# A change to a kernel

A Trainium2 kernel in raw Bass. Each change is traced through the code before it is run; then its result is given, and at the end why.

## The inputs

From the reference program:

~~~python
D_MODEL = 1024
BATCH = 1
SEQ = 1024
DEPTH = 1
DEC_BATCH = 8
DEC_SEQ = 4
PAST_LEN = 2048
PAGE_SIZE = 128
N_HEADS = 8
QK_NOPE = 64
QK_ROPE = 32
V_HEAD = 64
Q_RANK = 384
KV_RANK = 256
CONV_CH = 512
CONV_WIDTH = 31
D_ATT = N_HEADS * V_HEAD
D_MIX = D_ATT + CONV_CH
D_IN = Q_RANK + KV_RANK + QK_ROPE + 2 * CONV_CH
D_FF = 2816
PLE_DIM = 256
ROPE_BASE = 10000.0
EPS = 1e-6
Q_BLOCK = 128
SCALE = (QK_NOPE + QK_ROPE) ** -0.5
NEG_INF = -1e30
kernel_name = 'hymba_mla_conformer_macaron_ple_step'
~~~

The reference program's inputs, by name, type and shape:

~~~text
x_prompt: float32 [1, 1024, 1024]
x_sample: float32 [8, 4, 1024]
cache_ckv: float32 [1, 160, 128, 256]
cache_kpe: float32 [1, 160, 128, 32]
state_conv: float32 [1, 8, 30, 512]
page_table: int32 [8, 16]
p_prompt: float32 [1, 1, 1024, 256]
p_sample: float32 [1, 8, 4, 256]
g_ff1: float32 [1, 1024]
w1_gate: float32 [1, 1024, 2816]
w1_up: float32 [1, 1024, 2816]
w1_down: float32 [1, 2816, 1024]
g_mix: float32 [1, 1024]
w_in: float32 [1, 1024, 1696]
g_q: float32 [1, 384]
w_q_up: float32 [1, 384, 8, 96]
g_kv: float32 [1, 256]
w_uk: float32 [1, 256, 8, 64]
w_uv: float32 [1, 256, 8, 64]
conv_w: float32 [1, 31, 512]
conv_b: float32 [1, 512]
g_cn: float32 [1, 512]
b_cn: float32 [1, 512]
w_o: float32 [1, 1024, 1024]
g_ff2: float32 [1, 1024]
w2_gate: float32 [1, 1024, 2816]
w2_up: float32 [1, 1024, 2816]
w2_down: float32 [1, 2816, 1024]
g_ple: float32 [1, 1024]
w_pg: float32 [1, 1024, 1024]
b_pg: float32 [1, 1024]
w_pp: float32 [1, 256, 1024]
g_final: float32 [1024]
~~~

## The kernel

This version passes the check below. Parts that the changes do not touch are left out, as marked.

~~~python
from collections import namedtuple
from contextlib import ExitStack
import concourse.bass as bass
from concourse import mybir
P = 128
D_MODEL, SEQ, DEC_B, DEC_T = 1024, 1024, 8, 4
ROWS = SEQ + DEC_B * DEC_T
NRB = 3
RB = ROWS // NRB
KC = D_MODEL // P
D_FF = 2816
GROUPS = D_FF // (2 * P)
# ... lines 13 to 39 left out
SUMMED = ("T3", "T1", "T2", "T4")
T_USED = ("T2", "T3", "T1", "T4")
# ... lines 42 to 44 left out
FF_PROD = 2 * PROD0 + 2 * PROD * (GROUPS - 1)
FF_READ = 12 * GROUPS
FF_TAKE = FF_SCALED = 6 * (GROUPS - 1)
FF_SUMS = 10 * (GROUPS - 1)
FF_BLOCKS = 8 + 20 * (GROUPS - 1) + 4
PHASES = 2 + 3 * (GROUPS - 1) + 1
# ... lines 51 to 72 left out
Y_WIN = Y_FF1 + DOWN * GROUPS + 1
WIN_ORDER = [(j, r) for r in range(NRB) for j in range(6)]
for after, item in (((1, 0), "n1"), ((0, 1), "n2"), ((1, 2), "l0"), ((4, 2), "l1")):
# ... lines 76 to 83 left out
Y_PLE = Y_FF2 + DOWN * GROUPS + NRB
# ... lines 85 to 95 left out
def count(i, per, n):
    return n if i is None else per * i + n
At = namedtuple("At", "f i g prod read take sums m slot phase")
def gate_at(f, i, g):
    if g == 0:
        return At(f, i, GROUPS * f, FF_PROD * f, FF_READ * f, 0, 0, FF_BLOCKS * f, 0, PHASES * f)
    e = g - 1
    return At(f, i, GROUPS * f + g, FF_PROD * f + 2 * PROD0 + 2 * PROD * e, FF_READ * f + 12 * g, FF_TAKE * f + 6 * e,
# ... lines 104 to 109 left out
def down_at(f, i, g):
    b = gate_at(f, i, g + 1)
    if g == GROUPS - 1:
# ... lines 113 to 118 left out
def sample_slots():
    slots = []
    for g in range(2):
# ... lines 122 to 124 left out
        slots += [[("V", g, TILES - 1), ("U", g, 0)], [("W", g, 0)], [("O", g, 0)]]
# ... lines 126 to 152 left out
def program(nc, wstream, ffw, pairw, wpe_d, wn_d, ukT_d, xT, hist, gains, trig, ident_d, tri_d, smask_d, cache,
# ... lines 154 to 206 left out
    for name in ("T2", "T3", "T1", "T4"):
# ... lines 208 to 262 left out
    H = sb(zf, "H", [P, 2, ROWS], f32r)
    zi = scope()
    U = sb(zi, "U", [P, 2, ROWS])
    zi.close()
    L = sb(zf, "L", [P, 2, ROWS], f32r)
# ... lines 268 to 324 left out
    hid_high, hid_ready = sem("hid_high"), sem("hid_ready")
    b_made, t_made, x_hi, x_ready = sem("b_made"), sem("t_made"), sem("x_hi"), sem("x_ready")
# ... lines 327 to 359 left out
    def rows(r):
        return slice(r * RB, (r + 1) * RB)
# ... lines 362 to 382 left out
    def _(sp):
# ... lines 384 to 396 left out
        sp.dma_start(smask[:, :, :], smask_d).then_inc(const_in, 16)
        def weights(n):
            sp.dma_start(raw[n % RAW][:, :], wstream[n]).then_inc(raw_in[n % RAW], 16)
        def ffn_stream(f, after):
            blocks = FF_BLOCKS * f
            for phase in (1, 2):
                for x in range(HALVES):
                    sp.wait_ge(blk_ready, blocks + 4 * (phase - 1) + x + 1)
                    half(f, phase, x)
            with sp.Fori(0, GROUPS - 1) as i:
                for step, ready in enumerate(((12, 12, 14, 16), (17, 18, 19, 20), (24, 24, 26, 28))):
                    for x in range(HALVES):
                        sp.wait_ge(blk_ready, 20 * i + (blocks + ready[x]))
                        sp.dma_start(half_raw[x], ffw[3 * HALVES * i + (HALVES * (PHASES * f + 3 + step) + x)])\
                            .then_inc(half_in[x], 16)
            for x in range(RAW):
                sp.wait_ge(blk_ready, blocks + FF_BLOCKS - 2 + 2 * x)
                weights(after + x)
        ffn_stream(0, N_WIN)
        for n in range(N_WIN + RAW, N_WO):
            sp.wait_ge(w_split, n - RAW + 1)
            weights(n)
        sp.wait_ge(h_saved, 16 * NRB)
        sp.dma_start(cs[:, :, :], trig).then_inc(trig_in, 16)
        sp.dma_start(wpe[:, :], wpe_d).then_inc(wprep_in, 16)
        sp.dma_start(wn[:, :], wn_d).then_inc(wprep_in, 16)
        sp.dma_start(ukT[:, :], ukT_d).then_inc(uprep_in, 16)
        sp.wait_ge(pair_ready, T_WIN + 2 * NRB)
        for p in range(2):
            sp.dma_start(pw[p][:, :], pairw[p]).then_inc(pw_in[p], 16)
        sp.dma_start(ptab[:, :], ptab_d).then_inc(ptab_in, 16)
        sp.wait_ge(lat_norm, 2 * NRB)
        sp.dma_start(ckvT, ckv[:, :, :]).then_inc(out_state, 16)
        sp.wait_ge(kpe_ready, 1)
        sp.dma_start(kpeT, kpe[:, :]).then_inc(kpe_out, 16)
        sp.wait_ge(ptab_in, 16)
        for n in range(LOADS):
            if n == 0:
                sp.wait_ge(rope_done, GROUPS4)
            if n == 1:
                sp.wait_ge(proj_ready, Z_PRO)
            for p in (2, 3):
                if n == (4, 12)[p - 2]:
                    sp.wait_ge(proj_ready, (Z_PRO, proj_count(1, Z_PAIR))[p - 2])
                    sp.dma_start(pw[p % 2][:, :], pairw[p]).then_inc(pw_in[p % 2], 16)
            if n == 9:
                sp.wait_ge(hist_in, 16 * CC)
                sp.wait_ge(pair_free, 2 + T_FF2)
                sp.dma_start(convp, vext[:, :, SEQ:SEQ + HIST]).then_inc(out_state, 16)
                for c in range(CC):
                    sp.dma_start(convs[:, c], vs[:, c, :, DEC_T:DEC_T + HIST]).then_inc(out_state, 16)
            if n == 26:
                sp.wait_ge(proj_ready, proj_count(PAIRS - 1, 4))
                sp.dma_start(wuv[:, :, :], wuv_d).then_inc(wuv_in, 16)
            load_tile(sp, n, 0)
        sp.wait_ge(c_used, 2 * TILES)
        sp.wait_ge(q_rope, HEADS)
        def h_reload(r):
            sp.dma_start(h[:, :, rows(r)], hsave[:, :, rows(r)]).then_inc(h_back[r], 16)
        h_reload(0)
        sp.wait_ge(s_ready, UNITS)
        for s in range(RAW):
            sp.dma_start(raw[(N_WO + s) % RAW][:, :], wstream[N_WO + s]).then_inc(raw_in[(N_WO + s) % RAW], 16)
        h_reload(1)
        h_reload(2)
        for n in range(N_WO + RAW, N_PLE):
            sp.wait_ge(w_split, n - RAW + 1)
            weights(n)
        for x in range(HALVES):
            sp.wait_ge(w_split, N_PLE - RAW + x // 2 + 1)
            half(1, 0, x)
        ffn_stream(1, N_PLE)
        for n in range(N_PLE + RAW, N_ALL):
            sp.wait_ge(w_split, n - RAW + 1)
            weights(n)
        for i in (0, 2, 1, 3):
            if i < 2:
                sp.wait_ge(n32_ready, NRB + 1 + i + 1)
            else:
                sp.wait_ge(y_scaled, i)
# ... lines 477 to 486 stand in the diff
        pool.wait_ge(n_ready, 2 * NRB * KC)
        nc.gpsimd.memset(vext[:, :, 0:HIST], 0.0).then_inc(ready0, 1)
        for c in range(CC):
            pool.dma_start(vs[:, c, :, 0:HIST], hist[:, c]).then_inc(hist_in, 16)
        pool.wait_ge(ready0, 3)
        pool.wait_ge(rope_done, GROUPS4)
        def queries(p):
            if p:
                pool.wait_ge(s_ready, 2 * QB * p)
            for hh in range(2):
                hd = 2 * p + hh
                if hd:
                    pool.wait_ge(q_rope, hd)
                nc.gpsimd.tensor_copy(q[NOPE:NOPE + ROPE, hh, :],
                                      qpe[ROPE * (hd % 4):ROPE * (hd % 4 + 1), hd // 4, 0:SEQ]).then_inc(q_rope, 1)
        pool.wait_ge(ptab_in, 16)
        for n in range(LOADS):
            if n % TILES == 1:
                queries(n // TILES)
            if n == 1:
                pool.wait_ge(proj_ready, Z_PRO)
            load_tile(pool, n, 1)
        pool.wait_ge(out_state, 16 * (2 + CC))
        for r in range(NRB):
# ... lines 511 to 516 stand in the diff
        pool.wait_ge(one_free, 4 + Y_PLE + 2)
        nc.gpsimd.tensor_tensor(y_mid, y_mid, rstd[:, 1:2, :].broadcast_to([P, KC, RB]), ALU.mult).then_inc(y_scaled, 1)
        pool.wait_ge(y_scaled, 1)
        pool.dma_start(yT[:, :, rows(1)], y_mid).then_inc(y_out, 16)
        pool.wait_ge(one_free, 4 + Y_PLE + 3)
        for i in (2, 3):
            pool.wait_ge(y_gained, KC + 2 * (i - 1))
            nc.gpsimd.tensor_tensor(y_last[i], y_last[i], rstd[:, NRB - 1:NRB, :].broadcast_to([P, 2, RB]), ALU.mult)\
                .then_inc(y_scaled, 1)
        pool.wait_ge(y_out, 16 * (NRB - 1))
        pool.wait_ge(y_tail, 16 * len(y_last))
        pool.wait_ge(out_state, 16 * (2 + CC))
        pool.wait_ge(kpe_out, 16)
    @block.tensor
    def _(pe):
        def split_product(out, w_h, w_l, x_h, x_l, first, last, onto=False):
            nc.tensor.matmul(out, w_l, x_h, start=first, stop=False, skip_group_check=onto)
            nc.tensor.matmul(out, w_h, x_l, start=False, stop=False, skip_group_check=onto)
            return nc.tensor.matmul(out, w_h, x_h, start=False, stop=last, skip_group_check=onto)
        def contract(out, ring, r, chunks=KC, src=(n_hi, n_lo), cols=0, part=None, norm=None):
            for c in part or range(chunks):
                if norm is not None:
                    pe.wait_ge(n_ready, KC * (NRB * norm + r) + c + 1)
                w = slice(cols + c * P, cols + (c + 1) * P)
                last = split_product(out, whi[ring][:, w], wlo[ring][:, w], src[0][:, c, rows(r)],
                                     src[1][:, c, rows(r)], c == 0, c == chunks - 1)
            return last
        def row_sum(y, wait_sem, wait_val, src):
            pe.wait_ge(wait_sem, wait_val)
            pe.wait_ge(one_free, y + 1)
            nc.tensor.matmul(ps[:, 4 + y % 4, 0:RB], ones[:, :], src, start=True, stop=True).then_inc(one_ready, 1)
        def norm_sum(norm, r, y):
            row_sum(y, sq_summed, NRB * norm + r + 1, red[:, :])
        def ffn(f, y0, norm):
            def product(out, w, x_h, x_l, first, last, onto=False):
                for c in range(KH):
                    ins = split_product(out, bhi[w][:, c * P:(c + 1) * P], blo[w][:, c * P:(c + 1) * P], x_h(c), x_l(c),
                                        first and c == 0, last and c == KH - 1, onto)
                ins.then_inc(prod, 1)
            def plain(out, w, k_half, r, first, last):
                product(out, w, lambda c: n_hi[:, KH * k_half + c, rows(r)], lambda c: n_lo[:, KH * k_half + c, rows(r)],
                        first, last)
            def summed(out, w, name, first):
                pe.wait_ge(x_ready, len(T_USED) * f + T_USED.index(name) + 1)
                product(out, w, lambda c: XH[name][:, c, :], lambda c: XL[name][:, c, :], first, True, not first)
            def plain_unit(a, y=None):
                for r in range(NRB):
                    for fi in range(2):
                        j = 2 * r + fi
                        if y is None:
                            b = bank(j % 4)
                        else:
                            b = bank(4 + (y + j) % 4)
                            if j < 4:
                                pe.wait_ge(one_free, y + j + 1)
                        if j >= 4:
                            pe.wait_ge(dve_read, a.read + j - 3)
                        for x, k_half in ((0, 0), (1, 1)) if fi == 0 else ((2, 1), (3, 0)):
                            pe.wait_ge(blk_ready, a.m + x + 1)
                            w = (a.slot + x) % BLKS
                            for c in range(KH * k_half, KH * (k_half + 1)):
                                if y is None:
                                    pe.wait_ge(n_ready, KC * (NRB * norm + r) + c + 1)
                                ins = split_product(b, bhi[w][:, c % KH * P:(c % KH + 1) * P],
                                                    blo[w][:, c % KH * P:(c % KH + 1) * P], n_hi[:, c, rows(r)],
                                                    n_lo[:, c, rows(r)], x % 2 == 0 and c % KH == 0,
                                                    x % 2 == 1 and c % KH == KH - 1)
                            if r == NRB - 1 or x % 2:
                                ins.then_inc(prod, 1)
                    if y is None and norm == 0:
                        norm_sum(0, r, y0 - NRB + r)
                if y is None and norm:
                    norm_sum(norm, 2, y0 - 1)
            def unit(a, y=None):
                i = a.i
                def free(j):
                    if y is not None:
                        pe.wait_ge(one_free, count(i, DOWN, y + j + 1))
                def block(k):
                    pe.wait_ge(blk_ready, count(i, 20, a.m + k + 1))
                    return (a.slot + k) % BLKS
                def taken(n):
                    pe.wait_ge(act_read, count(i, 6, a.take + n))
                def read(n):
                    pe.wait_ge(dve_read, count(i, 12, a.read + n))
# ... lines 602 to 614 left out
                summed(ba, w, "T2", False)
# ... lines 616 to 620 left out
                summed(ba, w, "T1", False)
                w = block(5)
                taken(3)
                summed(bb, w, "T4", False)
# ... lines 625 to 630 left out
            def down_part(o, r, k, y, slot):
                w = slice(o % 4 * P, (o % 4 + 1) * P)
                b = (slot + 2 * (o // 4) + k) % BLKS
                return split_product(bank(4 + y % 4), bhi[b][:, w], blo[b][:, w], H[:, k, rows(r)], L[:, k, rows(r)],
                                     k == 0, k == 1)
            def down(d, y):
                pe.wait_ge(hid_ready, count(d.i, 3, 3 * (d.g + 1)))
                for half in range(2):
                    pe.wait_ge(blk_ready, count(d.i, 20, d.m + 2 * half + 2))
                    for r in range(NRB):
                        for o in range(4 * half, 4 * half + 4):
                            pe.wait_ge(one_free, count(d.i, DOWN, y + 1))
# ... lines 643 to 645 left out
            def down_last(d, y):
                pe.wait_ge(dve_read, FF_READ * (f + 1))
                pe.wait_ge(blk_ready, d.m + 4)
                for r in range(NRB):
# ... lines 650 to 652 left out
                    pe.wait_ge(hid_ready, 3 * GROUPS * (f + 1) - NRB + r + 1)
# ... lines 654 to 660 left out
            with pe.Fori(0, GROUPS - 1) as i:
# ... lines 662 to 664 left out
            down_last(down_at(f, None, GROUPS - 1), y0 + DOWN * (GROUPS - 1))
# ... lines 666 to 775 left out
        def sample_step(op, g, c):
# ... lines 777 to 822 left out
            if op == "W":
                pe.wait_ge(t_done, T_ORDER.index(("U", g, 0)) + 1)
# ... lines 825 to 970 left out
    def _(act):
# ... lines 972 to 996 left out
        def right_part(f):
            for c in range(KH):
                g0 = (G_FF1, G_FF2)[f] + c
                nc.scalar.activation(XF["T1"][:, c, :], h[:, c, rows(1)], ACT.Copy, scale=gain[:, g0:g0 + 1])\
                    .then_inc(b_made, 1)
        def operand_high(f, name):
            act.wait_ge(t_made, len(SUMMED) * f + SUMMED.index(name) + 1)
            nc.scalar.activation(XH[name][:, :, :], XF[name][:, :, :], ACT.Copy).then_inc(x_hi, 1)
        def consumed(a, n):
            act.wait_ge(prod, count(a.i, 22, a.prod + n))
        def raw_high(a, k, x=None):
            x = k if x is None else x
            act.wait_ge(half_in[x], count(a.i, 48, 16 * (a.phase + 1)))
            nc.scalar.activation(bhi[(a.slot + k) % BLKS][:, :], half_raw[x], ACT.Copy).then_inc(blk_hi, 1)
        def sum_high(a, k):
            act.wait_ge(s_made, count(a.i, 10, a.sums + {2: 3, 3: 4, 4: 5, 6: 3}[k]))
# ... lines 1013 to 1017 left out
        def silu(a, x):
            if a.g % GROUPS == 0 and a.i is None:
                act.wait_ge(dve_read, a.read + x + 1)
                t = TILE0[x]
            else:
                if x in (0, 2, 3):
                    act.wait_ge(q_scaled, count(a.i, 3, a.take // 2 + {0: 1, 2: 2, 3: 3}[x]))
                else:
                    act.wait_ge(dve_read, count(a.i, 12, a.read + x + 1))
                t = TILES7[x]
            nc.scalar.activation(cell(G, t), cell(G, t), ACT.Silu).then_inc(g_silu, 1)
        def hid(b, r):
            if b.g % GROUPS == 0 and b.i is None:
                act.wait_ge(dve_read, b.read + 2 * r + 2)
            elif r == 0:
                act.wait_ge(gated, count(b.i, 3, b.take // 2 - 1 + 3))
            else:
                act.wait_ge(dve_read, count(b.i, 12, b.read + 4 + r))
            nc.scalar.activation(H[:, :, rows(r)], U[:, :, rows(r)], ACT.Copy).then_inc(hid_high, 1)
# ... lines 1037 to 1055 left out
        def group(f, i, g, y0):
# ... lines 1057 to 1059 left out
            after = gate_at(f, i, g + 1) if i is not None or g < GROUPS - 1 else None
# ... lines 1061 to 1087 left out
            act.wait_ge(one_ready, count(i, DOWN, y + DOWN // 2))
            raw_high(b, 1)
            sum_high(b, 2)
            act.wait_ge(one_ready, count(i, DOWN, y + DOWN))
            sum_high(b, 3)
            sum_high(b, 4)
            take(b, 1, ba, U, TILES7[0])
# ... lines 1095 to 1098 left out
            take(b, 5, ba, U, TILES7[3])
            raw_high(b, 7, 3)
            take(b, 6, bb, U, TILES7[2])
            next_blocks(b, after, down_at(f, None, GROUPS - 1) if after is None else None)
        def groups(f, y0):
            with act.Fori(0, GROUPS - 2) as i:
                group(f, i, 1, y0)
            group(f, None, GROUPS - 1, y0)
            b = up_at(f, None, GROUPS - 1)
# ... lines 1108 to 1114 left out
        def first_up(f):
            a, b, after = gate_at(f, None, 0), up_at(f, None, 0), gate_at(f, None, 1)
            operand_high(f, "T3")
            operand_high(f, "T1")
            silu(a, 4)
            silu(a, 5)
            operand_high(f, "T2")
            operand_high(f, "T4")
# ... lines 1123 to 1168 left out
        y = Y_FF1 + DOWN * (GROUPS - 1)
# ... lines 1170 to 1283 left out
        def sample_step(op, g, c):
# ... lines 1285 to 1305 left out
            if op == "U":
# ... lines 1307 to 1432 left out
        y = Y_FF2 + DOWN * (GROUPS - 1)
# ... lines 1434 to 1469 left out
            if i in (15, 19):
                squares(4, (i - 15) // 4, ple_added, i + 1)
            if i == 20:
                for c in range(4):
                    gained(y_mid[:, c, :], c, 1)
                act.wait_ge(sq_summed, 4 * NRB + 2)
                nc.scalar.activation(sq[:, 0:4, :], h[:, 0:4, rows(NRB - 1)], ACT.Square).then_inc(sq_ready, 1)
            if i >= 21:
                last_square(i - 17)
            if i in (17, 21):
                norm_root((i - 17) // 4, Y_PLE + (i - 17) // 4)
            if i == 21:
                for c in range(4, KC):
                    gained(y_mid[:, c, :], c, 1)
            if i >= 22:
                gained(y_last[2][:, i - 22, :], i - 18, NRB - 1)
        last_square(KC - 1)
        gained(y_last[3][:, 0, :], KC - 2, NRB - 1)
        gained(y_last[3][:, 1, :], KC - 1, NRB - 1)
        norm_root(2, Y_PLE + 2)
    @block.vector
    def _(ve):
        step = Tally(ve, dve_step)
        def low(n, ring):
            ve.wait_ge(w_hi, n + 1)
            nc.vector.tensor_tensor(wlo[ring][:, :], raw[n % RAW][:, :], whi[ring][:, :].bitcast(f32), ALU.subtract)\
                .then_inc(w_split, 1)
        def norm_sum(norm, r, y):
            ve.wait_ge(sq_ready, NRB * norm + r + 1)
            if y is not None:
                ve.wait_ge(one_ready, y + 1)
            nc.vector.tensor_tensor(sq[:, 0:4, :], sq[:, 0:4, :], sq[:, 4:8, :], ALU.add).then_inc(sq_half, 1)
            ve.wait_ge(sq_half, 2 * (NRB * norm + r) + 1)
            nc.vector.tensor_tensor(sq[:, 0:2, :], sq[:, 0:2, :], sq[:, 2:4, :], ALU.add).then_inc(sq_half, 1)
            ve.wait_ge(sq_half, 2 * (NRB * norm + r) + 2)
            nc.vector.tensor_tensor(red[:, :], sq[:, 0, :], sq[:, 1, :], ALU.add).then_inc(sq_summed, 1)
        def norm_recip(norm, r):
            ve.wait_ge(root, NRB * norm + r + 1)
            nc.vector.reciprocal(rstd[:, r, :], rstd[:, r, :]).then_inc(one_free, 1)
        def norm_scale(norm, r, y, g0):
            ve.wait_ge(one_free, 4 + y + 1)
            for c in range(KC):
                last = nc.vector.scalar_tensor_tensor(out=n32[:, c, :], in0=h[:, c, rows(r)],
                                                      scalar=gain[:, g0 + c:g0 + c + 1], in1=rstd[:, r, :],
                                                      op0=ALU.mult, op1=ALU.mult)
            last.then_inc(n32_ready, 1)
        def norm_low(r):
            ve.wait_ge(n_high, KC * (NRB + r + 1))
            nc.vector.tensor_tensor(n_lo[:, :, rows(r)], n32[:, :, :], n_hi[:, :, rows(r)].bitcast(f32),
                                    ALU.subtract).then_inc(n_ready, KC)
        def gain_low(norm, r, g0):
            for c in range(KC):
                ve.wait_ge(n_high, KC * (NRB * norm + r) + c + 1)
                nc.vector.scalar_tensor_tensor(out=n_lo[:, c, rows(r)], in0=h[:, c, rows(r)],
                                               scalar=gain[:, g0 + c:g0 + c + 1],
                                               in1=n_hi[:, c, rows(r)].bitcast(f32), op0=ALU.mult,
                                               op1=ALU.subtract).then_inc(n_ready, 1)
        def add_tile(o, r, y, factor, base=0):
            ve.wait_ge(one_ready, base + (y + 1))
            nc.vector.scalar_tensor_tensor(out=h[:, o, rows(r)], in0=ps[:, 4 + y % 4, 0:RB], scalar=factor,
                                           in1=h[:, o, rows(r)], op0=ALU.mult, op1=ALU.add).then_inc(one_free, 1)
        def embed_low(r):
            n = N_PLE + PLE_ORDER.index(f"p{r}")
            ve.wait_ge(w_hi, n + 1)
            nc.vector.tensor_tensor(hid_lo[:, :, rows(r)], raw[n % RAW][:, 0:VC * RB].rearrange("p (c n) -> p c n", c=VC),
                                    hid_hi[:, :, rows(r)].bitcast(f32), ALU.subtract).then_inc(w_split, 1)
        def operand_sum(f, name):
            n = SUMMED.index(name)
            if n == 0:
                ve.wait_ge(b_made, KH * (f + 1))
            else:
                ve.wait_ge(t_made, len(SUMMED) * f + n)
            left, op = {"T3": ("T1", ALU.subtract), "T1": ("T1", ALU.subtract), "T2": ("T1", ALU.add),
                        "T4": ("T2", ALU.subtract)}[name]
            k_half, r = {"T3": (1, 1), "T1": (0, 0), "T2": (1, 1), "T4": (1, 0)}[name]
            for c in range(KH):
                g0 = (G_FF1, G_FF2)[f] + KH * k_half + c
                last = nc.vector.scalar_tensor_tensor(out=XF[name][:, c, :], in0=h[:, KH * k_half + c, rows(r)],
                                                      scalar=gain[:, g0:g0 + 1], in1=XF[left][:, c, :],
                                                      op0=ALU.mult, op1=op)
# ... lines 1550 to 1555 stand in the diff
            ve.wait_ge(prod, count(a.i, 22, a.prod + n))
        def block_low(a, k, src):
            w = (a.slot + k) % BLKS
            ve.wait_ge(blk_hi, count(a.i, 20, a.m + k + 1))
            nc.vector.tensor_tensor(blo[w][:, :], src, bhi[w][:, :].bitcast(f32), ALU.subtract).then_inc(blk_ready, 1)
        def raw_low(a, k, x=None):
            block_low(a, k, half_raw[k if x is None else x])
        def sum_low(a, k):
            block_low(a, k, s4[:, :] if k == 6 else bsum[(a.slot + k) % BLKS][:, :])
        A11, A12, A22, A21 = half_raw
        def arrived(a, x):
            ve.wait_ge(half_in[x], count(a.i, 48, 16 * (a.phase + 1)))
        def sums_first(a):
            w = (a.slot + 2) % BLKS
            arrived(a, 2)
            arrived(a, 3)
            nc.vector.tensor_tensor(bsum[w][:, :], A21, A22, ALU.add).then_inc(s_made, 1)
            arrived(a, 0)
            ve.wait_ge(s_made, count(a.i, 10, a.sums + 1))
            nc.vector.tensor_tensor(bsum[w][:, :], bsum[w][:, :], A11, ALU.subtract).then_inc(s_made, 1)
            arrived(a, 1)
            ve.wait_ge(s_made, count(a.i, 10, a.sums + 2))
            nc.vector.tensor_tensor(s4[:, :], A12, bsum[w][:, :], ALU.subtract).then_inc(s_made, 1)
        def sums_second(a):
            nc.vector.tensor_tensor(bsum[(a.slot + 3) % BLKS][:, :], A11, A21, ALU.subtract).then_inc(s_made, 1)
        def sums_third(a):
            nc.vector.scalar_tensor_tensor(out=bsum[(a.slot + 4) % BLKS][:, :], in0=A21, scalar=-1.0, in1=A22,
                                           op0=ALU.mult, op1=ALU.subtract).then_inc(s_made, 1)
        def add_bank(a, n, b, t, x):
            consumed(a, n)
            ve.wait_ge(act_read, count(a.i, 6, a.take + {0: 1, 2: 3, 3: 2}[x]))
            if x == 2:
                ve.wait_ge(act_read, count(a.i, 6, a.take + 3))
            nc.vector.tensor_tensor(cell(t, TILES7[x]), cell(t, TILES7[x]), bank(b), ALU.add).then_inc(dve_read, 1)
        def scale(a, x):
            ve.wait_ge(dve_read, count(a.i, 12, a.read + x + 1))
            t = TILES7[x]
            nc.vector.tensor_tensor(cell(G, t), cell(G, t), rstd[:, t[1], :], ALU.mult).then_inc(q_scaled, 1)
        def scale_from(b, t):
            nc.vector.tensor_tensor(cell(G, t), bank(b), rstd[:, t[1], :], ALU.mult).then_inc(dve_read, 1)
        def scale_again(a, r):
            if a.g % GROUPS == 0 and a.i is None:
                n = 2 * r + 2
            else:
                n = (4, 5, 6)[r]
            ve.wait_ge(g_silu, count(a.i, 6, 6 * a.g + n))
            g = G[:, :, rows(r)]
            nc.vector.tensor_tensor(g, g, rstd[:, r:r + 1, :].broadcast_to([P, 2, RB]), ALU.mult).then_inc(g_final, 1)
        def gate_with(b, x):
            t = TILES7[x]
            ve.wait_ge(dve_read, count(b.i, 12, b.read + x + 1))
# ... lines 1607 to 1616 stand in the diff
                                           in1=h[:, o, rows(r)], op0=ALU.mult, op1=ALU.add).then_inc(one_free, 1)
        def adds(i, y0, lo, hi):
            for x in range(lo, hi):
                half, rest = divmod(x, DOWN // 2)
                add_down(i, 4 * half + rest % 4, rest // 4, y0 + x)
        def group(f, i, g, y0):
            t, a, b, d = up_at(f, i, g - 1), gate_at(f, i, g), up_at(f, i, g), down_at(f, i, g - 1)
            if i is not None:
                t = b._replace(g=b.g - 1, prod=b.prod - 22, read=b.read - 12, take=b.take - 6)
            after = gate_at(f, i, g + 1) if i is not None or g < GROUPS - 1 else None
            last_down = down_at(f, None, GROUPS - 1)
# ... lines 1628 to 1635 stand in the diff
            consumed(a, 4)
            scale_from(1, TILES7[1])
            sum_low(a, 6)
            raw_low(a, 7, 3)
            add_bank(a, 7, 0, G, 2)
            scale(a, 2)
            raw_low(d, 0)
            raw_low(d, 1)
            add_bank(a, 8, 3, G, 3)
            scale(a, 3)
            raw_low(d, 2)
            consumed(a, 10)
            scale_from(0, TILES7[4])
            raw_low(d, 3)
            consumed(a, 11)
            scale_from(2, TILES7[5])
            adds(i, y, 0, 4)
            scale_again(a, 0)
            adds(i, y, 4, 6)
            scale_again(a, 1)
            adds(i, y, 6, 8)
            scale_again(a, 2)
            raw_low(b, 0)
            adds(i, y, 8, 14)
            sums_first(b)
            adds(i, y, 14, 16)
            raw_low(b, 1)
            adds(i, y, 16, 18)
            sum_low(b, 2)
            adds(i, y, 18, DOWN)
            sums_second(b)
            sums_third(b)
            sum_low(b, 3)
            sum_low(b, 4)
            raw_low(b, 5, 2)
            add_bank(b, 3, bc, U, 0)
            ve.wait_ge(g_final, count(i, 3, 3 * (a.g + 1)))
            gate_with(b, 0)
            consumed(b, 4)
            gate_from(be, TILES7[1])
            sum_low(b, 6)
            raw_low(b, 7, 3)
            add_bank(b, 7, ba, U, 2)
            gate_with(b, 2)
            raw_low(after or last_down, 0)
            raw_low(after or last_down, 1)
            add_bank(b, 8, bb, U, 3)
            gate_with(b, 3)
# ... lines 1684 to 1690 stand in the diff
                sums_second(after)
                sum_low(after, 3)
                consumed(b, 11)
# ... lines 1694 to 1700 stand in the diff
                raw_low(last_down, 3)
                consumed(b, 11)
                gate_from(bc, TILES7[5])
        def groups(f, y0):
            with ve.Fori(0, GROUPS - 2) as i:
# ... lines 1706 to 1713 stand in the diff
        def first_up(f, y0):
            a, b, after = gate_at(f, None, 0), up_at(f, None, 0), gate_at(f, None, 1)
            def up_tile(j):
                consumed(b, (1, 2, 3, 4, 6, 8)[j])
                ve.wait_ge(g_final, 3 * a.g + j // 2 + 1)
                gate_from(4 + (y0 + j) % 4, TILE0[j])
            up_tile(0)
            operand_sum(f, "T3")
            up_tile(1)
            operand_sum(f, "T1")
            scale_again(a, 2)
            up_tile(2)
            operand_sum(f, "T2")
            operand_low(f, "T3")
# ... lines 1728 to 1734 stand in the diff
            up_tile(4)
            sums_first(after)
            sum_low(after, 2)
            consumed(b, 7)
            sums_second(after)
            sum_low(after, 3)
            operand_low(f, "T4")
            up_tile(5)
            sums_third(after)
        ve.wait_ge(gain_in, 16)
        first = gate_at(0, None, 0)
        raw_low(first, 0)
        for c in range(KC):
            ve.wait_ge(n_high, c + 1)
            nc.vector.scalar_tensor_tensor(out=n_lo[:, c, rows(0)], in0=h[:, c, rows(0)],
                                           scalar=gain[:, G_FF1 + c:G_FF1 + c + 1], in1=n_hi[:, c, rows(0)].bitcast(f32),
                                           op0=ALU.mult, op1=ALU.subtract).then_inc(n_ready, 1)
            if c == KH - 1:
                raw_low(first, 1)
        raw_low(first, 2)
        raw_low(first, 3)
        norm_sum(0, 0, None)
        gain_low(0, 1, G_FF1)
        raw_low(up_at(0, None, 0), 0)
        norm_recip(0, 0)
        norm_sum(0, 1, Y_NORM1)
        ve.wait_ge(one_free, 4 + Y_NORM1 + 1)
        first_gate(first, 0)
        first_gate(first, 1)
        gain_low(0, 2, G_FF1)
        scale_again(first, 0)
        norm_recip(0, 1)
        norm_sum(0, 2, Y_NORM1 + 1)
        ve.wait_ge(one_free, 4 + Y_NORM1 + 2)
        first_gate(first, 2)
        first_gate(first, 3)
        for x in range(1, HALVES):
            raw_low(up_at(0, None, 0), x)
        scale_again(first, 1)
        norm_recip(0, 2)
        ve.wait_ge(one_free, 4 + Y_NORM1 + 3)
        first_gate(first, 4)
        first_gate(first, 5)
        first_up(0, Y_FF1)
        groups(0, Y_FF1)
        y = Y_FF1 + DOWN * (GROUPS - 1)
        for o in range(KC):
            add_down(None, o, 0, y + o)
        low(N_WIN, 0)
        low(N_WIN + 1, 1)
        norm_sum(1, 0, None)
        for o in range(KC):
            add_down(None, o, 1, y + KC + o)
        norm_recip(1, 0)
        norm_scale(1, 0, y + 2 * KC, G_MIX)
        for o in range(4):
            add_down(None, o, 2, y + 2 * KC + 1 + o)
        norm_low(0)
        for o in range(4, KC):
            add_down(None, o, 2, y + 2 * KC + 1 + o)
        norm_sum(1, 1, y + 2 * KC)
        low(N_WIN + 2, 2)
        low(N_WIN + 3, 3)
        low(N_WIN + 4, 4)
        def take(j, r):
            yy = Y_WIN + WIN_ORDER.index((j, r))
            ve.wait_ge(one_ready, yy + 1)
            dst = (cq[:, j, rows(r)] if j < QC else ckv[:, j - QC, rows(r)] if j < QC + VC else kpe[:, rows(r)])
            src = ps[:, 4 + yy % 4, 0:RB] if j < QC + VC else ps[0:ROPE, 4 + yy % 4, 0:RB]
            nc.vector.tensor_copy(dst, src).then_inc(one_free, 1)
        def lat_sum(i):
            c = (QC, VC)[i % 2]
            ve.wait_ge(lat_sq, i + 1)
            for x in range(1, c):
                last = nc.vector.tensor_tensor(sqs[:, 0, :], sqs[:, 0, :], sqs[:, x, :], ALU.add)
                if x < c - 1:
                    step.hit(last)
                    step.sync()
            last.then_inc(lat_red, 1)
        def lat_apply(i):
# ... lines 1815 to 1984 left out
        def low_av(s):
            p, i = block_of(s)
            ve.wait_ge(av_hi, s + 1)
            nc.vector.tensor_tensor(n_lo[:, p, i * P:(i + 1) * P], ps[:, 6, 0:P],
                                    n_hi[:, p, i * P:(i + 1) * P].bitcast(f32), ALU.subtract).then_inc(av_lo, 1)
# ... lines 1990 to 2070 left out
        nc.vector.tensor_tensor(n_lo[:, 0:PAIRS, SEQ:ROWS],
                                ps[:, 7, TOK:TOK + PAIRS * NEW].rearrange("p (a n) -> p a n", a=PAIRS),
                                n_hi[:, 0:PAIRS, SEQ:ROWS].bitcast(f32), ALU.subtract).then_inc(av_lo, 1)
# ... lines 2074 to 2081 left out
        def conv_low(r):
            ve.wait_ge(ln_hi, r + 1)
            nc.vector.tensor_tensor(n_lo[:, CC:KC, rows(r)], cacc[:, :, rows(r)],
                                    n_hi[:, CC:KC, rows(r)].bitcast(f32), ALU.subtract).then_inc(ln_lo, 1)
# ... lines 2086 to 2144 left out
        y = Y_FF2 + DOWN * (GROUPS - 1)
# ... lines 2146 to 2223 left out
def kernel(x_prompt, x_sample, cache_ckv, cache_kpe, state_conv, page_table, p_prompt, p_sample,
# ... lines 2225 to 2239 left out
    def ffn_halves(wg, wu, wd):
# ... lines 2241 to 2246 left out
        for x in range(2, 2 * GROUPS, 2):
            halves += unit(g, x) + down(x - 2) + unit(u, x)
        return np.stack(halves + down(2 * GROUPS - 2))
# ... lines 2250 to 2319 left out
~~~

## The check

Each version is built for the chip and then run in the instruction-level simulator with its race detector on. The run must end, and the outputs must be finite and agree with the reference within bounds. A version can fail by a data race, a semaphore race, a deadlock, NaN or inf, wrong values, a read of memory that it has not written, or a refusal by the build. The simulator fills memory that was never written with NaN and refuses most reads of bytes that still belong to an earlier tile.

## Change 1, to the kernel above

~~~diff
--- before.py
+++ after.py
@@ -477,10 +477,17 @@
             sp.dma_start(yT[:, 2 * i:2 * i + 2, rows(NRB - 1)], y_last[i]).then_inc(y_tail, 16)
     @block.gpsimd
     def _(pool):
+        def hidden_low(f):
+            with pool.Fori(0, GROUPS) as g:
+                for r in range(NRB):
+                    pool.wait_ge(hid_high, 3 * g + (3 * GROUPS * f + r + 1))
+                    nc.gpsimd.tensor_tensor(L[:, :, rows(r)], U[:, :, rows(r)], H[:, :, rows(r)].bitcast(f32), ALU.subtract)\
+                        .then_inc(hid_ready, 1)
         nc.gpsimd.memset(ones[:, :], 1.0).then_inc(ready0, 1)
         nc.gpsimd.memset(stat[:, 23:24], EPS).then_inc(ready0, 1)
         nc.gpsimd.memset(stat[:, 16:17], 0.0).then_inc(pair_free, 2)
         nc.gpsimd.memset(stat[:, 17:18], 0.0).then_inc(one_free, 4)
+        hidden_low(0)
         for r in range(NRB):
             pool.wait_ge(n32_ready, r + 1)
             pool.dma_start(hsave[:, :, rows(r)], h[:, :, rows(r)]).then_inc(h_saved, 16)
@@ -511,6 +518,7 @@
             pool.wait_ge(ln_cent, r + 1)
             nc.gpsimd.tensor_tensor(lnsq[:, r, :, :], cacc[:, :, rows(r)], cacc[:, :, rows(r)], ALU.mult)\
                 .then_inc(ln_sq, 1)
+        hidden_low(1)
         pool.wait_ge(n32_ready, NRB + 1)
         pool.dma_start(yT[:, :, rows(0)], n32[:, :, :]).then_inc(y_out, 16)
         pool.wait_ge(y_gained, KC)
@@ -1550,6 +1558,8 @@
             last.then_inc(t_made, 1)
         def operand_low(f, name):
             ve.wait_ge(x_hi, len(SUMMED) * f + SUMMED.index(name) + 1)
+            if name in ("T1", "T2"):
+                ve.wait_ge(t_made, len(SUMMED) * f + SUMMED.index({"T1": "T2", "T2": "T4"}[name]) + 1)
             nc.vector.tensor_tensor(XL[name][:, :, :], XF[name][:, :, :], XH[name][:, :, :].bitcast(f32), ALU.subtract)\
                 .then_inc(x_ready, 1)
         def consumed(a, n):
@@ -1607,10 +1617,6 @@
             nc.vector.tensor_tensor(cell(U, t), cell(U, t), cell(G, t), ALU.mult).then_inc(gated, 1)
         def gate_from(b, t):
             nc.vector.tensor_tensor(cell(U, t), bank(b), cell(G, t), ALU.mult).then_inc(dve_read, 1)
-        def hid_low_part(b, r):
-            ve.wait_ge(hid_high, count(b.i, 3, 3 * b.g + r + 1))
-            nc.vector.tensor_tensor(L[:, :, rows(r)], U[:, :, rows(r)], H[:, :, rows(r)].bitcast(f32), ALU.subtract)\
-                .then_inc(hid_ready, 1)
         def add_down(i, o, r, y):
             ve.wait_ge(one_ready, count(i, DOWN, y + 1))
             nc.vector.scalar_tensor_tensor(out=h[:, o, rows(r)], in0=bank(4 + y % 4), scalar=0.5,
@@ -1628,8 +1634,6 @@
             y = y0 + DOWN * (g - 1)
             ba, be, bc, bb = (4 + (y0 + j) % 4 for j in range(4))
             sum_low(a, 4)
-            hid_low_part(t, 1)
-            hid_low_part(t, 2)
             raw_low(a, 5, 2)
             add_bank(a, 3, 2, G, 0)
             scale(a, 0)
@@ -1684,7 +1688,6 @@
             consumed(b, 9)
             if after is not None:
                 sums_first(after)
-                hid_low_part(b, 0)
                 sum_low(after, 2)
                 consumed(b, 10)
                 gate_from(ba, TILES7[4])
@@ -1694,7 +1697,6 @@
                 gate_from(bc, TILES7[5])
                 sums_third(after)
             else:
-                hid_low_part(b, 0)
                 raw_low(last_down, 2)
                 consumed(b, 10)
                 gate_from(ba, TILES7[4])
@@ -1706,8 +1708,6 @@
                 group(f, i, 1, y0)
             group(f, None, GROUPS - 1, y0)
             b = up_at(f, None, GROUPS - 1)
-            hid_low_part(b, 1)
-            hid_low_part(b, 2)
         def first_gate(a, j):
             consumed(a, (1, 2, 3, 4, 6, 8)[j])
             scale_from(j % 4, TILE0[j])
@@ -1728,7 +1728,6 @@
             up_tile(3)
             operand_sum(f, "T4")
             operand_low(f, "T1")
-            hid_low_part(b, 0)
             operand_low(f, "T2")
             raw_low(after, 0)
             raw_low(after, 1)
~~~

### Trace

1. The hunks, in order.
- Pool block: a new `hidden_low(f)`, a `Fori` of GROUPS = 2816/256 = 11 trips with three instructions each. It reads U and H, writes L, waits `hid_high` and increments `hid_ready`. `hidden_low(0)` stands after the four memsets.
- `hidden_low(1)` stands after the `ln_sq` loop and before `n32_ready` NRB + 1.
- `operand_low`: an extra `t_made` wait for T1 and T2.
- Vector: `hid_low_part` is deleted along with its calls: (t,1), (t,2), (b,0) twice, (b,1) and (b,2) in `groups`, and (b,0) in `first_up`.

2. Do the counts agree? For f=0, g=0 the Pool waits are 1, 2, 3; for g=5 they are 16, 17, 18; for g=10 they are 31, 32, 33. For f=1 the base is 33: g=0 gives 34..36 and g=10 gives 64..66. The deleted form waited `3 * b.g + r + 1`, with b.g = 11f + g, so the values match. `hid_ready` gains 33 per f. The consumer in `down` waits `3 * (d.g + 1)`, and `down_last` waits `3 * GROUPS * (f + 1) - NRB + r + 1`, which is 31, 32, 33 for f=0 and 64, 65, 66 for f=1. Every printed increment by Vector is gone, so Pool is the only visible producer. The counts close.

3. What memory is touched? `zi = scope()`, `U = sb(zi, ...)`, `zi.close()`, `L = sb(zf, ...)`: U's space is released before L is allocated, so L very probably lies on U's bytes, and the subtraction is in place. Out and in0 then have the same [P, 2, 352] pattern, element for element. Row block r of L depends only on row block r of U and H, so other blocks are not damaged. For Pool each Q7 core works on its own 16 partitions, and no instruction reads what another core wrote in the previous Pool instruction. Here each r touches different columns anyway.

4. Is the operand legal on Pool? U is fp32 in SBUF, H is f32r bitcast to f32, and L is f32r in SBUF. No PSUM operand appears, which is the Trainium skill's PSUM rule for GpSimd. `tensor_tensor` on gpsimd with `ALU.mult` is already used on [P, KC, RB]; subtract computes in fp32 like the Vector form. The Trainium skill does not say that an f32r output is barred on Pool, so a small doubt stays with the builder. The wait expression `3 * g + (const)` has the shape of sp's `20 * i + (...)`.

5. Can U be overwritten while Pool still reads it? Formerly the low part stood in Vector's own queue ahead of the later Vector writes. Take group g=1, y = y0. The next Vector write to U is `add_bank(b, 3, bc, U, 0)`, after `adds(i, y, 18, DOWN)`, whose last `add_down` waits `one_ready` y + DOWN. That value needs the last down product of group 0, and PE's `down` first waits `hid_ready` 3. Pool has then finished all three row blocks. ACT's first write, `take(b, 1, ba, U, TILES7[0])`, comes after `act.wait_ge(one_ready, count(i, DOWN, y + DOWN))`. The same holds for g=5 and g=10 with the shifted counts. This closes, including PE's reads of L on the same bytes.

6. Can Pool overwrite L while PE reads the earlier group's L? Pool for group g waits `hid_high` 3g + r + 1, raised by `hid(b, r)`. That waits on `gated` or `dve_read` values from the up half of g, which both engines reach only after `one_ready` y + DOWN for g − 1. The previous down products are therefore complete. H's rewriting by ACT passes the same gate, so Pool's read of the older H is also over.

7. Does Pool start before all of U's row block is complete? In g=0, `hid` for r=0 waits `dve_read` b.read + 2, i.e. both tiles of the row. Later r=0 waits the third `gated`, and r=1, 2 wait `dve_read` +5 and +6. The H copy already reads the whole [P, 2, RB] block of U, so a `hid_high` increment covers exactly what Pool reads. In-place writing additionally needs other readers of U finished: `gate_with` is the only one seen, and its completion is `gated`.

8. What did Vector's removed `hid_high` waits order besides L? In `first_up`, `hid_low_part(b, 0)` stood between the T1 and T2 low parts. ACT issues `operand_high` T2 and T4 in the printed part with no `hid` before them, so `hid_high` 1 seems to have implied `x_hi` for T4 and hence `t_made` 4. `operand_sum` T4 reads `XF["T2"]`. If XL["T2"] lies on XF["T2"], that read must end before `operand_low` T2 writes. The new wait is 4f + 3 + 1 = 4f + 4, exactly that sum. For T1 the new wait is 4f + 3, the T2 sum that reads `XF["T1"]`; `operand_sum(f, "T4")` already waits it.

9. Could these new waits hang? Vector's order is sum T3, T1, T2, low T3, tile 3, sum T4, low T1, low T2. All four `t_made` increments are issued before both waits, so they are met without help from another engine. T3 and T4 low parts have no other sum reading their XF.

10. In `group`, the waits for (t,1), (t,2) came before new writes to G. Does Vector's `scale_from(1, TILES7[1])` still follow the earlier `gate_from` reads of G? `scale(a, 0)` stands before it and waits `dve_read` a.read + 1, which includes all twelve reads of the previous group. `add_bank(a, 3, 2, G, 0)` waits `act_read`, i.e. ACT's own write of that cell. ACT's lines ordering that write are left out; no printed ACT line waits `hid_ready`.

11. PSUM: did PE's down products rely on Vector's place in its queue? They write banks 4..7, which the up tiles also used. `hid_ready` 3(g+1) still implies `hid_high`, which implies `dve_read` for all six up tiles, so those banks have been read. `down_last` further waits `dve_read` FF_READ * (f + 1).
Block low parts wait `blk_hi`, raised by ACT behind its own waits; SP's `blk_ready` counts of 20 per group do not change.

12. End of FF1: Vector now goes directly to `add_down(None, o, 0, ...)`, which needs `one_ready` after `hid_ready` 31 only, while Pool may still work on r=1 and r=2. Next come `low(N_WIN, 0)` and `norm_sum(1, 0, None)`. Would their outputs hit U or H? PE still reads L and H of r=1, 2 at this time in the earlier version too, so a buffer on those bytes would have collided with PE already. Pool touches only those bytes, and before PE does.

13. Pool queue order. `hidden_low(0)` precedes `hsave`; that needs `n32_ready` 1, after `norm_scale(1, 0, ...)`. No `hid_high` in FF1 depends on `h_saved`, vext or the tile loads, all of which belong after FF1. `ones`, EPS and the `one_free` 4 increment remain ahead of the loop. `hidden_low(1)` follows the LN squares, which feed the mixer output that FF2 consumes, and precedes the output steps, whose `n32_ready` NRB + 1 comes after FF2. FF2 has no visible need for a later Pool instruction. No cycle forms.

14. Weighing. The riskiest access is Pool's read of U and write of L against the next group's U writes; `one_ready` y + DOWN behind `hid_ready` 3(g+1) closes it. The one side effect of the removed waits, T2's low part against T4's sum, is covered by the new `t_made` wait. What remains is unseen aliasing and the builder's view of an f32r output from Pool. The forecast is that the version passes.

Verdict before the run: it passes the check (chance of passing: 88 in 100).

### Result

The version passed the check. It also gave the right result on a Trainium2 chip.

## Why change 1 passed

A near version failed with a data race:

~~~text
RaceCondition: Single-core race (core 0)
WRITE(xl_T2) without proper synchronization with prior op READ(xf_T2) which is DVE instruction #71, but this WRITE is only synchronized with DVE instructions through #68.
Prior Instruction I-12831 : DVE TensorScalarPtr wait:S[t_made]>=3 out=[dt.float32@xf_T4_set:[[1408, 128], [1, 352]]] in=[dt.float32@h_set+4224:[[8448, 128], [1, 352]], dt.float32@gain_set+4:[[189, 128], [1, 1]], dt.float32@xf_T2_set:[[1408, 128], [1, 352]]] op0=AluOpType.mult reverse0=False op1=AluOpType.subtract reverse1=False apply_transpose=False is_tensor_scalar_addr=False is_scalar_tensor_tensor=True is_tensor_tensor_scan=False negate_second_output=False 
[cut]
~~~

From that version to this one:

~~~diff
--- before.py
+++ after.py
@@ -1559,4 +1559,6 @@
         def operand_low(f, name):
             ve.wait_ge(x_hi, len(SUMMED) * f + SUMMED.index(name) + 1)
+            if name in ("T1", "T2"):
+                ve.wait_ge(t_made, len(SUMMED) * f + SUMMED.index({"T1": "T2", "T2": "T4"}[name]) + 1)
             nc.vector.tensor_tensor(XL[name][:, :, :], XF[name][:, :, :], XH[name][:, :, :].bitcast(f32), ALU.subtract)\
                 .then_inc(x_ready, 1)
~~~

The easiest place to break was outside the hidden-state subtraction that moved. The sum for T4 reads `XF["T2"]`, and `operand_low(f, "T2")` writes `XL["T2"]`. The near run shows that these overlap: its message pairs a write of `xl_T2` with the read of `xf_T2` by DVE #71, while the write is ordered only through #68. That read is the T4 sum, whose wait is `t_made` 3.

In the kernel before the change `hid_low_part(b, 0)` stood between the T1 and T2 low parts and waited `hid_high`. In the printed ACT order, `operand_high(f, "T4")` comes first and waits `t_made` 4f + 4, so `hid_high` very likely carried that order (the lines up to ACT's first `hid` are left out). Moving the subtraction to Pool removed this wait.

The added wait restores it directly: for T2 it is `t_made` 4f + 4, which the T4 sum's last instruction raises. The nearest rule in the Trainium skill is that program order on DVE does not make a same-engine read-after-write safe, so a wait or an explicit drain is needed. The skill measures only that direction; the message shows that the race detector asks the same for a read followed by a write.

The move itself holds because `hid_ready` still gains 33 per feed-forward, and the next writes to U wait `one_ready` behind `hid_ready`. The version also gave the right result on the chip.

The trace in hindsight. The forecast was right. Step 8 decided it: the removed wait had ordered T4's read of `XF["T2"]` before T2's low part, and the new wait is 4f + 4. Step 9 rightly found all four `t_made` increments issued before both waits.

Step 7 is false where it says "`gate_with` is the only one seen". `add_bank(b, 3, bc, U, 0)` also reads `cell(U, ...)`, and ACT's `hid` reads U. No fault follows, since `gate_with` waits on `dve_read`, and Pool waits `hid_high`, which ACT's `hid` raises.

Step 3 guessed that L lies on U. Step 10 rested on left-out ACT lines, and step 8's link from `hid_high` to T4 partly did too. The result settles the doubt about Pool writing an f32r output, and the near run confirms the overlap of `XL["T2"]` and `XF["T2"]`.

To carry over. When an instruction moves to another engine, list what its removed wait also ordered for its neighbours on the old queue, especially a later write over a buffer that an earlier instruction of that engine reads, and see that a wait, direct or through another engine, or an explicit drain still gives that order.
